# A change to a kernel

A Trainium2 kernel in Tile for eight cores. Each change is traced through the code before it is run; then its result is given, and at the end why.

## The reference

~~~python
import jax, jax.numpy as jnp
from jax import lax
import numpy as np
D_MODEL = 1024
BATCH = 1
SEQ = 1024
DEPTH = 1
CHUNK = 64
Q_BLOCK = 128
HEAD_DIM = 64
FOX_HEADS = 8
SB_HEADS = 8
FOX_WIDTH = FOX_HEADS * HEAD_DIM
SB_WIDTH = SB_HEADS * HEAD_DIM
MIX_WIDTH = FOX_WIDTH + SB_WIDTH
IN_SPLITS = (FOX_WIDTH, FOX_WIDTH, FOX_WIDTH, FOX_WIDTH, FOX_HEADS,
             SB_WIDTH, SB_WIDTH, SB_WIDTH, SB_WIDTH)
IN_WIDTH = 4 * FOX_WIDTH + FOX_HEADS + 4 * SB_WIDTH
DEEPNORM_ALPHA = (2.0 * DEPTH) ** 0.25
DEEPNORM_BETA = (8.0 * DEPTH) ** -0.25
LN_EPS = 1e-5
kernel_name = "hybrid_fox_stickbreaking_deepnorm_adaln"
def _layer_norm(x, gain=None, bias=None):
    xf = x.astype(jnp.float32)
    mu = jnp.mean(xf, axis=-1, keepdims=True)
    var = jnp.mean(jnp.square(xf - mu), axis=-1, keepdims=True)
    y = (xf - mu) * lax.rsqrt(var + LN_EPS)
    if gain is not None:
        y = y * gain.astype(jnp.float32) + bias.astype(jnp.float32)
    return y
def _split_columns(h):
    outs, off = [], 0
    for w in IN_SPLITS:
        outs.append(h[..., off:off + w])
        off += w
    return outs
def _to_heads(t, n_heads):
    b, s, _ = t.shape
    return t.reshape(b, s, n_heads, HEAD_DIM).transpose(0, 2, 1, 3)
def _from_heads(t):
    b, h, s, d = t.shape
    return t.transpose(0, 2, 1, 3).reshape(b, s, h * d)
def _fox_block(q, k, v, f_q, f_k, q_pos, k_pos):
    scale = HEAD_DIM ** -0.5
    s = jnp.einsum('bhqd,bhkd->bhqk', q, k).astype(jnp.float32) * scale
    s = s + (f_q[..., :, None] - f_k[..., None, :])
    causal = k_pos[None, :] <= q_pos[:, None]
    s = jnp.where(causal, s, -jnp.inf)
    p = jax.nn.softmax(s, axis=-1)
    return jnp.einsum('bhqk,bhkd->bhqd', p.astype(v.dtype), v)
def _stick_breaking_block(q, k, v, q_pos, k_pos):
    scale = HEAD_DIM ** -0.5
    z = jnp.einsum('bhqd,bhkd->bhqk', q, k).astype(jnp.float32) * scale
    strict = k_pos[None, :] < q_pos[:, None]
    log_beta = jax.nn.log_sigmoid(z)
    log_keep = jnp.where(strict, jax.nn.log_sigmoid(-z), 0.0)
    later = lax.cumsum(log_keep, axis=3, reverse=True) - log_keep
    w = jnp.where(strict, jnp.exp(log_beta + later), 0.0)
    return jnp.einsum('bhqk,bhkd->bhqd', w.astype(v.dtype), v)
def setup_float32(seed: int = 0) -> dict:
    key = jax.random.key(0)
    ks = jax.random.split(key, 16)
    x = jax.random.normal(ks[0], (BATCH, SEQ, D_MODEL), jnp.float32)
    c = jax.random.normal(ks[1], (BATCH, D_MODEL), jnp.float32)
    w_ada = jax.random.normal(ks[2], (DEPTH, D_MODEL, 3 * D_MODEL), jnp.float32) * (0.5 * D_MODEL ** -0.5)
    b_ada = 0.02 * jax.random.normal(ks[3], (DEPTH, 3 * D_MODEL), jnp.float32)
    col_scale = []
    for idx, w in enumerate(IN_SPLITS):
        is_value = idx in (2, 6)
        col_scale.append(jnp.full((w,), DEEPNORM_BETA if is_value else 1.0, jnp.float32))
    col_scale = jnp.concatenate(col_scale)
    w_in = jax.random.normal(ks[4], (DEPTH, D_MODEL, IN_WIDTH), jnp.float32) * (D_MODEL ** -0.5) * col_scale
    b_f = 2.0 + 0.5 * jax.random.normal(ks[5], (DEPTH, FOX_HEADS), jnp.float32)
    w_out = jax.random.normal(ks[6], (DEPTH, MIX_WIDTH, D_MODEL), jnp.float32) * (MIX_WIDTH ** -0.5) * DEEPNORM_BETA
    ln_g = 1.0 + 0.02 * jax.random.normal(ks[7], (DEPTH, D_MODEL), jnp.float32)
    ln_b = 0.02 * jax.random.normal(ks[8], (DEPTH, D_MODEL), jnp.float32)
    return {"x": x, "c": c, "w_ada": w_ada, "b_ada": b_ada, "w_in": w_in, "b_f": b_f,
            "w_out": w_out, "ln_g": ln_g, "ln_b": ln_b}
def reference_float32(x, c, w_ada, b_ada, w_in, b_f, w_out, ln_g, ln_b):
    dtype = x.dtype
    seq = x.shape[1]
    n_blocks = seq // Q_BLOCK
    pos = jnp.arange(seq, dtype=jnp.int32)
    for layer in range(DEPTH):
        mod = jax.nn.silu(c) @ w_ada[layer] + b_ada[layer]
        shift = mod[:, :D_MODEL]
        scale = mod[:, D_MODEL:2 * D_MODEL]
        gate = mod[:, 2 * D_MODEL:]
        u = (_layer_norm(x) * (1.0 + scale[:, None, :].astype(jnp.float32))
             + shift[:, None, :].astype(jnp.float32)).astype(dtype)
        h = u @ w_in[layer]
        fq, fk, fv, fg, ff, sq, sk, sv, sg = _split_columns(h)
        log_f = jax.nn.log_sigmoid(ff.astype(jnp.float32) + b_f[layer].astype(jnp.float32))
        f_cum = jnp.cumsum(log_f, axis=1).transpose(0, 2, 1)
        fq, fk, fv = _to_heads(fq, FOX_HEADS), _to_heads(fk, FOX_HEADS), _to_heads(fv, FOX_HEADS)
        sq, sk, sv = _to_heads(sq, SB_HEADS), _to_heads(sk, SB_HEADS), _to_heads(sv, SB_HEADS)
        fox_out, sb_out = [], []
        for i in range(n_blocks):
            qs, ke = i * Q_BLOCK, (i + 1) * Q_BLOCK
            q_pos, k_pos = pos[qs:ke], pos[:ke]
            fox_out.append(_fox_block(fq[:, :, qs:ke], fk[:, :, :ke], fv[:, :, :ke],
                                      f_cum[:, :, qs:ke], f_cum[:, :, :ke], q_pos, k_pos))
            sb_out.append(_stick_breaking_block(sq[:, :, qs:ke], sk[:, :, :ke], sv[:, :, :ke],
                                                q_pos, k_pos))
        y_fox = _from_heads(jnp.concatenate(fox_out, axis=2)) * jax.nn.silu(fg)
        y_sb = _from_heads(jnp.concatenate(sb_out, axis=2)) * jax.nn.silu(sg)
        y = jnp.concatenate([y_fox, y_sb], axis=-1) @ w_out[layer]
        resid = DEEPNORM_ALPHA * x.astype(jnp.float32) + gate[:, None, :].astype(jnp.float32) * y.astype(jnp.float32)
        x = _layer_norm(resid, ln_g[layer], ln_b[layer]).astype(dtype)
    return x
_drawn_inputs = setup_float32
def setup_float32(seed=0):
    import zlib
    import numpy as np
    out = dict(_drawn_inputs(seed))
    spreads = {}
    factors = {'b_ada': 8.0, 'b_f': 64.0, 'ln_g': 8.19, 'ln_b': 8.56}
    for name, (base, spread) in spreads.items():
        noise = np.random.default_rng([zlib.crc32(name.encode()), seed]).standard_normal(out[name].shape)
        drawn = base * np.exp(spread * noise) if base else spread * noise
        out[name] = __import__('jax').numpy.asarray(drawn.astype(out[name].dtype))
    for name, factor in factors.items():
        out[name] = (out[name] * factor).astype(out[name].dtype)
    return out
def setup_inputs():
    return {k: jnp.asarray(v).astype(jnp.bfloat16) for k, v in setup_float32(0).items()}
def reference(**inputs):
    out = reference_float32(**{k: v.astype(jnp.float32) for k, v in inputs.items()})
    return jax.tree.map(lambda v: v.astype(jnp.bfloat16), out)
~~~

## The kernel

This version passes the check below.

~~~python
import contextlib
from concourse import mybir
import concourse.bass as bass
from concourse import dve_ops
from concourse.libnrt import PhysicalAddress, get_dma_mask_from_physical, logical_to_physical_core_id
F32 = mybir.dt.float32
BF = mybir.dt.bfloat16
AF = mybir.ActivationFunctionType
ALU = mybir.AluOpType
ALPHA = 2.0 ** 0.25
EPS = 1e-5
NEG = -1e30
GROUPS = [list(range(8))]
PIECES = [(0, 512), (512, 768), (768, 1024)]
def input_shard_spec():
    cores = ("core_a", "core_b", "hbm")
    return {"c": (None, cores), "w_ada": (None, cores, None), "x": (None, cores, None)}
def kernel(tc, ins, outs):
    nc = tc.nc
    ET = mybir.EngineType
    with contextlib.ExitStack() as es:
        sb = es.enter_context(tc.sbuf_pool(name="sb", bufs=1))
        pa = es.enter_context(tc.psum_pool(name="pa", bufs=2))
        pb = es.enter_context(tc.psum_pool(name="pb", bufs=3))
        pc = es.enter_context(tc.psum_pool(name="pc", bufs=1))
        es.enter_context(tc.manual_schedule(engines={ET.PE, ET.Activation, ET.DVE, ET.SP, ET.Pool}))
        _body(tc, nc, ins, outs[0], sb, pa, pb, pc, es)
def _body(tc, nc, ins, out, sb, pa, pb, pc, es):
    x, c, w_ada, b_ada = ins["x"], ins["c"], ins["w_ada"], ins["b_ada"]
    w_in, b_f, w_out = ins["w_in"], ins["b_f"], ins["w_out"]
    ln_g, ln_b = ins["ln_g"], ins["ln_b"]
    V, A, G, PE, SP = nc.vector, nc.scalar, nc.gpsimd, nc.tensor, nc.sync
    def T(shape, dt, name):
        return sb.tile(shape, dt, name=name)
    def PA(name, dt=F32):
        return pa.tile([128, 2, 512], dt, name=name, tag="A")
    def PB(name, dt=F32):
        return pb.tile([128, 512], dt, name=name, tag="B")
    def PC(name, dt=F32):
        return pc.tile([128, 512], dt, name=name, tag="C")
    def after(ins_, on):
        tc.add_manual_dep(ins_.ins, on.ins.name,
                          mybir.DependencyInfo(mybir.DependencyClass.Sync, mybir.DependencyReason.DATA), reason="queue order")
    def mm(out_, lhsT, rhs, start, stop=True, skip=False, **kw):
        return PE.matmul(out_, lhsT=lhsT, rhs=rhs, start=start, stop=stop, skip_group_check=skip, **kw)
    ccol = T([128, 1], BF, "ccol")
    A.dma_start(out=ccol[:], in_=c[0:1, :].rearrange("o p -> p o"))
    xm = T([128, 1024], BF, "xm")
    for i in range(2):
        SP.dma_start(out=xm[:, i * 512:(i + 1) * 512], in_=x[0, :, i * 512:(i + 1) * 512])
    wa = T([128, 3072], BF, "wa")
    A.dma_start(out=wa[:, 1024:2048], in_=w_ada[0, :, 1024:2048])
    bada = T([24, 128], BF, "bada")
    A.dma_start(out=bada[:], in_=b_ada[0].rearrange("(t p) -> t p", p=128))
    W = T([128, 8, 513], BF, "W")
    goff = {0: (0, 2056), 1: (512, 2568), 2: (1536, 3592), 3: (1024, 3080)}
    def loadw(g, eng, id_):
        return [eng.dma_start(
            out=W[:, :, g * 128 + s * 64: g * 128 + (s + 1) * 64],
            in_=w_in[0, :, bass.ds(id_ * 64 + goff[g][s], 64)].rearrange("(t p) c -> p t c", p=128)) for s in range(2)]
    pid = SP.partition_id()
    loadw(3, SP, pid)
    SP.dma_start(out=W[:, :, 512:513], in_=w_in[0, :, bass.ds(pid + 2048, 1)].rearrange("(t p) c -> p t c", p=128))
    loadw(0, SP, pid)
    pieces = []
    for i, (a0, a1) in enumerate(PIECES):
        R = (a1 - a0) // 8
        nt = 128 // R
        pieces.append(dict(i=i, a0=a0, a1=a1, w=a1 - a0, h=a0 // 512, nj=a1 // 128, R=R, nt=nt, cw=1024 // nt,
                           Y=T([128, a1 - a0], BF, f"Y{i}"), ya=T([128, 8, R], BF, f"ya{i}"),
                           gat=T([128, 8, 1024 // nt], BF, f"gat{i}")))
    allcol = T([128, 8, 8], F32, "allcol")
    allsh = T([128, 8, 8], F32, "allsh")
    xd = nc.dram_tensor("xd", [8, 128, 1024], BF)
    allgate = T([128, 8, 8], F32, "allgate")
    uT = [T([128, 8, 2, 128], BF, f"uT{h}") for h in range(4)]
    gat2 = T([128, 8, 256], BF, "gatx")
    gat3 = T([128, 8, 512], BF, "gaty")
    gat4 = T([128, 8, 256], BF, "gatz")
    bufs = [allcol, allgate] + uT + [p["ya"] for p in pieces] + [p["gat"] for p in pieces] + [gat2, gat3, gat4, allsh, xd]
    SH, XD = len(bufs) - 2, len(bufs) - 1
    idb = T([128, 128], BF, "idb")
    G.memset(idb[:], 0.0)
    G.affine_select(idb[:], idb[:], pattern=[[-1, 128]], compare_op=ALU.not_equal, fill=1.0, base=0, channel_multiplier=1)
    mh = T([128, 1], F32, "mh")
    G.memset(mh[:], -0.5)
    cx = es.enter_context(tc.collective(replica_groups=GROUPS, shared_outs=[b_[:] for b_ in bufs], sems=len(bufs) + 1))
    def exchange(k, src, **pat):
        n_ = cx.remote_dma_broadcast_einops(bufs[k][:] if not 2 <= k < 6 else bufs[k][:].rearrange("p r t s -> p r (t s)"),
                                            src, remote_sem=cx.sems[k], **pat)
        return lambda: cx.wait_inc(cx.sems[k], n_, acquire=[bufs[k][:]])
    wrm = T([128, 512], BF, "wrm")
    V.memset(wrm[:], 0.0)
    qa = T([128, 1024], BF, "qa")
    ka = T([128, 1024], BF, "ka")
    qf = T([128, 1024], BF, "qf")
    kf = T([128, 1024], BF, "kf")
    qs = T([128, 1024], BF, "qs")
    ks = T([128, 1024], BF, "ks")
    VV = T([128, 8, 128], BF, "VV")
    for t_ in (ks[0:64, :], qf[64:128, :], kf[64:128, :]):
        V.memset(t_, 0.0)
    def warm(n, name):
        d_ = PA(name)[:, 0, :]
        for _ in range(n):
            mm(d_, wrm[:, 0:128], wrm[:], True)
    th = T([128, 1], F32, "th")
    cs = T([128, 1], BF, "cs")
    A.activation(th[:], ccol[:], AF.Tanh, scale=0.5)
    ones64 = T([128, 64], BF, "ones64")
    G.memset(ones64[:], 1.0)
    selS = T([128, 8, 32], BF, "selS")
    G.memset(selS[:], 1.0)
    G.affine_select(selS[:], selS[:], pattern=[[1, 8], [-1, 32]], compare_op=ALU.is_gt, fill=0.0, base=0, channel_multiplier=0)
    ML = T([128, 8, 128], BF, "ML")
    NL = T([128, 8, 128], BF, "NL")
    ctri = T([128, 128], F32, "ctri")
    onesf = T([128, 128], F32, "onesf")
    idf = T([128, 128], F32, "idf")
    selN = T([128, 128], BF, "selN")
    for t_, v_ in ((ML, 0.0), (NL, 0.0)):
        G.memset(t_[:].rearrange("p a b -> p (a b)").bitcast(F32), v_)
    for t_, v_ in ((ctri, 1.0), (onesf, 1.0), (idf, 0.0)):
        G.memset(t_[:], v_)
    G.memset(selN[64:96, :], 0.0)
    G.memset(selN[96:128, :], 1.0)
    st = T([128, 2, 6], F32, "st")
    mv = T([128, 2], F32, "mv")
    for i in range(2):
        V.bn_stats(st[:, i, :], xm[:, i * 512:(i + 1) * 512])
    V.scalar_tensor_tensor(cs[:], th[:], 1.0, ccol[:], op0=ALU.add, op1=ALU.mult)
    V.bn_aggr(mv[:], st[:].rearrange("p a b -> p (a b)"))
    ve1 = T([128, 1], F32, "ve1")
    rs1 = T([128, 1], F32, "rs1")
    V.tensor_scalar(ve1[:], mv[:, 1:2], EPS, None, op0=ALU.add)
    G.tensor_tensor(rs1[:], ve1[:], mh[:], op=ALU.pow)
    pm = PC("pm")
    for j in range(8, 16):
        mm(pm[:, j:j + 1], wa[:, j * 128:(j + 1) * 128], cs[:], j == 8, skip=True)
    warm(2, "warmt")
    nmr = T([128, 1], F32, "nmr")
    xn = T([128, 1024], BF, "xn")
    xnT = [T([128, 256], BF, f"xnT{h}") for h in range(4)]
    V.scalar_tensor_tensor(nmr[:], mv[:, 0:1], -1.0, rs1[:], op0=ALU.mult, op1=ALU.mult)
    A.activation(xn[:, 512:1024], xm[:, 512:1024], AF.Identity, bias=nmr[:, 0:1], scale=rs1[:, 0:1])
    V.tensor_scalar(xn[:, 0:256], xm[:, 0:256], mv[:, 0:1], rs1[:, 0:1], op0=ALU.subtract, op1=ALU.mult)
    colS, colH, colG = (T([128, 8], F32, f"col{k}") for k in range(3))
    colop = V.tensor_scalar(colS[:], pm[:, 8:16], 0.5, None, op0=ALU.mult)
    V.tensor_scalar(xn[:, 256:512], xm[:, 256:512], mv[:, 0:1], rs1[:, 0:1], op0=ALU.subtract, op1=ALU.mult)
    rcv_col = exchange(0, colS[:], repeat="R p f -> S p R f")
    rcv_u = []
    for h in range(4):
        tp = PB(f"tp{h}", BF)
        for t in range(2):
            PE.transpose(tp[:, t * 128:(t + 1) * 128], xn[:, (h * 2 + t) * 128:(h * 2 + t + 1) * 128], idb[:])
        ev = V.tensor_copy(xnT[h][:], tp[:, 0:256])
        rcv_u.append(exchange(2 + h, xnT[h][:], repeat="R p f -> S p R f"))
        if h == 0:
            after(SP.dma_start(out=wa[:, 0:1024], in_=w_ada[0, :, 0:1024]), ev)
    tpc = PC("tpc", BF)
    PE.transpose(tpc[:, 0:24], bada[:], idb[0:24, 0:24])
    bT = T([128, 24], F32, "bT")
    V.tensor_copy(bT[:], tpc[:, 0:24])
    def xrows():
        xf = xd.rearrange("r p c -> (r p) c")
        for p in pieces:
            R, cw = p["R"], p["cw"]
            for e in range(p["nt"]):
                SP.dma_start(out=p["xr"][e * R:(e + 1) * R, :], in_=xf[bass.ds(pid * R + p["a0"], R), e * cw:(e + 1) * cw])
    rcv_col()
    for r_ in rcv_u:
        r_()
    msum = T([128, 16], F32, "msum")
    V.tensor_reduce(msum[:, 8:16], allcol[:].rearrange("p r j -> p j r"), axis=mybir.AxisListType.X, op=ALU.add)
    sc1 = T([128, 8], F32, "sc1")
    V.scalar_tensor_tensor(sc1[:], msum[:, 8:16], 1.0, bT[:, 8:16], op0=ALU.add, op1=ALU.add)
    shT = T([128, 8], BF, "shT")
    Wm = T([128, 8, 513], BF, "Wm")
    def scalew(lo, hi, ts=range(8)):
        return [V.tensor_scalar(Wm[:, t, lo:hi], W[:, t, lo:hi], sc1[:, t:t + 1], None, op0=ALU.mult) for t in ts]
    bias = T([128, 3], F32, "bias")
    def biasof(gk):
        bp = PC(f"bp{gk}")
        for t in range(8):
            mm(bp[:, 0:1], W[:, t, gk * 128:(gk + 1) * 128], shT[:, t:t + 1], t == 0, t == 7)
        V.tensor_copy(bias[:, gk:gk + 1], bp[:, 0:1])
    warm(5, "warm1")
    scalew(384, 513)
    scq = scalew(0, 128)
    for ins_ in loadw(1, SP, pid):
        after(ins_, scq[4])
    bfc = T([128, 1], BF, "bfc")
    SP.dma_start(out=bfc[:], in_=b_f[0:1, bass.ds(pid, 1)].to_broadcast([128, 1]))
    marks = {}
    wo = T([128, 8, 1024], BF, "wo")
    lng, lnb = {}, {}
    for p in pieces:
        i, R, nt, cw = p["i"], p["R"], p["nt"], p["cw"]
        p["xr"] = T([128, cw], BF, f"xr{i}")
        if R not in lng:
            lng[R] = T([128, cw], BF, f"lng{R}")
            lnb[R] = T([128, cw], BF, f"lnb{R}")
    wv = w_out[0].rearrange("(s r d) c -> s d r c", s=2, d=64)
    def late():
        after(SP.dma_start(out=wa[:, 2048:3072], in_=w_ada[0, :, 2048:3072]), marks["colH"])
        loadw(2, SP, pid)
        SP.dma_start(out=wo[0:64, :, :], in_=wv[0])
    def later():
        after(SP.dma_start(out=wo[64:128, :, :], in_=wv[1]), marks["colG"])
        for R in lng:
            nt, cw = 128 // R, 1024 * R // 128
            for e in range(nt):
                SP.dma_start(out=lng[R][e * R:(e + 1) * R, :], in_=ln_g[0:1, e * cw:(e + 1) * cw].to_broadcast([R, cw]))
                SP.dma_start(out=lnb[R][e * R:(e + 1) * R, :], in_=ln_b[0:1, e * cw:(e + 1) * cw].to_broadcast([R, cw]))
    def shift():
        V.tensor_reduce(msum[:, 0:8], allsh[:].rearrange("p r j -> p j r"), axis=mybir.AxisListType.X, op=ALU.add)
        V.tensor_tensor(shT[:], msum[:, 0:8], bT[:, 0:8], op=ALU.add)
    vb = T([128, 129], F32, "vb")
    qs8 = T([128, 1], F32, "qs8")
    def biases():
        bp = PC("bp")
        for t in range(8):
            mm(bp[:, 0:129], shT[:, t:t + 1].to_broadcast([128, 128]), W[:, t, 384:513], t == 0, skip=True)
        for t in range(8):
            mm(bp[:, 132:133], W[:, t, 0:128], shT[:, t:t + 1], False, skip=True)
        V.tensor_copy(vb[:], bp[:, 0:129])
        V.tensor_copy(bias[:, 0:1], bp[:, 132:133])
        V.tensor_scalar(qs8[:], bias[:, 0:1], 0.125, None, op0=ALU.mult)
    mF = T([128, 128], BF, "mF")
    mS = T([128, 128], BF, "mS")
    idn = T([128, 128], BF, "idn")
    hA = T([128, 128], BF, "hA")
    hB = T([128, 128], BF, "hB")
    ntri = T([128, 128], BF, "ntri")
    pairM = {R: T([128, 128], F32, f"pairM{R}") for R in lng}
    pairN = {R: T([128, 128], F32, f"pairN{R}") for R in lng}
    epc = {R: T([128, 1], F32, f"epc{R}") for R in lng}
    V.memset(qs[0:64, :], 0.0)
    for R, m_ in epc.items():
        V.memset(m_[:], EPS / (ALPHA * ALPHA) * 1024 * R / 128)
    zer = T([128, 8], F32, "zer")
    V.memset(zer[:], 0.0)
    nlx = T([128, 8], F32, "nlx")
    V.memset(nlx[:, 0:1], 0.0)
    V.memset(ML[:, :, 98:101], -1.0)
    V.memset(NL[:, :, 96:98], 1.0)
    for t_, v_ in [(idn, 0.0), (hA, 0.0), (hB, 0.0), (mF, 0.0), (mS, 0.0), (ntri, -1.0)] + [(m_, 0.0) for m_ in pairM.values()]:
        V.memset(t_[:], v_)
    ks8 = ks[0:32, :].rearrange("p (b k) -> p b k", b=8)
    G.affine_select(ks8, ks8, pattern=[[-1, 8], [0, 128]], compare_op=ALU.not_equal, fill=-1.0, base=0, channel_multiplier=1)
    G.affine_select(ctri[:], ctri[:], pattern=[[1, 128]], compare_op=ALU.is_ge, fill=0.0, base=0, channel_multiplier=-1)
    G.affine_select(idn[:], idn[:], pattern=[[-1, 128]], compare_op=ALU.not_equal, fill=-1.0, base=0, channel_multiplier=1)
    G.affine_select(selN[96:128, :], selN[96:128, :], pattern=[[0, 128]], compare_op=ALU.is_ge, fill=0.0, base=-2, channel_multiplier=1)
    G.affine_select(selN[96:128, :], selN[96:128, :], pattern=[[0, 128]], compare_op=ALU.is_ge, fill=0.0, base=4, channel_multiplier=-1)
    tpre = T([128, 1], F32, "tpre")
    A.activation(tpre[:], mh[:], AF.Softplus)
    BIG, SM, HU = 1e25, 1e-10, 1e12
    pm2 = PC("pm2")
    def shiftcol():
        for j in range(8):
            mm(pm2[:, j:j + 1], wa[:, j * 128:(j + 1) * 128], cs[:], j == 0, skip=True)
        marks["colH"] = V.tensor_scalar(colH[:], pm2[:, 0:8], 0.5, None, op0=ALU.mult)
        return exchange(SH, colH[:], repeat="R p f -> S p R f")
    def put(t_, base, cm, fill, op=ALU.not_equal, step=1):
        G.affine_select(t_, t_, pattern=[[step, 128]], compare_op=op, fill=fill, base=base, channel_multiplier=cm)
    put(hA[0:64, :], 0, -2, BIG)
    put(hA[0:64, :], -1, -2, 1.0)
    put(hB[0:64, :], 1, 2, -HU, ALU.is_ge, -1)
    put(hB[0:64, :], -1, -2, -SM)
    put(hA[64:128, :], 0, -2, 1.0)
    put(hA[64:128, :], -1, -2, BIG)
    put(hB[64:128, :], -1, -2, -HU, ALU.is_ge, 1)
    put(hB[64:128, :], -1, -2, -SM)
    vp = [PB(f"vp{b}") for b in range(3)]
    def vmm(ts):
        for sti in range(8):
            b, i = divmod(sti, 3)
            for t in ts:
                mm(vp[b][:, i * 129:(i + 1) * 129], uT[t // 2][:, sti, t % 2, :], Wm[:, t, 384:513], t == 0 and i == 0, skip=True)
    QK0 = PA("qk0")
    def qk0(ts):
        for t in ts:
            for h in range(2):
                mm(QK0[:, h, :], Wm[:, t, 0:128], uT[t // 2][:, 4 * h:4 * h + 4, t % 2, :], t == 0, t == 7)
    def scaleact(lo, hi, ts):
        for t in ts:
            A.activation(Wm[:, t, lo:hi], W[:, t, lo:hi], AF.Identity, scale=sc1[:, t:t + 1])
    negb = T([128, 1], F32, "negb")
    for tq in range(4):
        vmm(range(2 * tq, 2 * tq + 2))
        if tq == 2:
            shiftcol()()
            late()
        qk0(range(2 * tq, 2 * tq + 2))
    scalew(128, 256, range(4))
    scaleact(128, 256, range(4, 8))
    shift()
    biases()
    V.scalar_tensor_tensor(negb[:], bfc[:], -1.0, vb[:, 128:129], op0=ALU.mult, op1=ALU.subtract)
    nlf = T([128, 8], F32, "nlf")
    for b in range(3):
        n = 3 if b < 2 else 2
        v3 = vp[b][:, 0:n * 129].rearrange("p (a b) -> p a b", b=129)
        A.activation(nlf[:, b * 3:b * 3 + n], v3[:, :, 128], AF.Softplus, bias=negb[:], scale=-1.0)
    def vadd(b):
        n = 3 if b < 2 else 2
        v3 = vp[b][:, 0:n * 129].rearrange("p (a b) -> p a b", b=129)
        V.tensor_tensor(VV[:, b * 3:b * 3 + n, :], v3[:, :, 0:128],
                        vb[:, 0:128].rearrange("p (o c) -> p o c", o=1).to_broadcast([128, n, 128]), op=ALU.add)
    V.tensor_tensor_scan(nlx[:, 1:8], nlf[:, 0:7], zer[:, 0:7], 0.0, op0=ALU.add, op1=ALU.add)
    vadd(0)
    vadd(1)
    vadd(2)
    k0 = PA("k0")
    kt = {0: k0[:, 0, :]}
    def kmm(h, ts):
        if h not in kt:
            kt[h] = PC("k1")[:]
        for t in ts:
            mm(kt[h], Wm[:, t, 128:256], uT[t // 2][:, 4 * h:4 * h + 4, t % 2, :], t == 0, t == 7)
    G.affine_select(mF[:], mF[:], pattern=[[1, 128]], compare_op=ALU.is_ge, fill=NEG, base=0, channel_multiplier=-1)
    G.affine_select(mS[:], mS[:], pattern=[[1, 128]], compare_op=ALU.is_gt, fill=NEG, base=0, channel_multiplier=-1)
    G.affine_select(ntri[:], ntri[:], pattern=[[-1, 128]], compare_op=ALU.is_ge, fill=0.0, base=0, channel_multiplier=1)
    G.affine_select(idf[:], idf[:], pattern=[[-1, 128]], compare_op=ALU.not_equal, fill=1.0, base=0, channel_multiplier=1)
    idr = T([128, 128], mybir.dt.float32r, "idr")
    G.tensor_copy(idr[:], idf[:])
    def nfrow(h):
        np_ = PB(f"nr{h}")
        for b in range(4):
            mm(np_[:, b * 128:(b + 1) * 128], NL[:, 4 * h + b, :], idb[:], True)
        (A.copy if h == 0 else V.tensor_copy)(kf[96:101, h * 512:(h + 1) * 512], np_[96:101, :])
    nfb = T([128, 1024], F32, "nfb")
    def nfbc(h):
        nbp = PB(f"nbp{h}")
        mm(nbp[:], selN[64:128, :], kf[64:128, h * 512:(h + 1) * 512], True)
        A.copy(nfb[:, h * 512:(h + 1) * 512], nbp[:])
    kmm(0, range(8))
    A.activation(qa[:, 512:1024], QK0[:, 1, :], AF.Identity, bias=qs8[:, 0:1], scale=0.125)
    A.activation(qa[:, 0:512], QK0[:, 0, :], AF.Identity, bias=qs8[:, 0:1], scale=0.125)
    ms = k0[:, 1, :]
    for gk in (1, 2):
        for t in range(8):
            mm(ms[:, gk - 1:gk], W[:, t, gk * 128:(gk + 1) * 128], shT[:, t:t + 1], gk == 1 and t == 0, skip=True)
    for j in range(8):
        mm(ms[:, 2 + j:3 + j], wa[:, (16 + j) * 128:(17 + j) * 128], cs[:], False, skip=True)
    marks["colG"] = V.tensor_scalar(colG[:], ms[:, 2:10], 0.5, None, op0=ALU.mult)
    V.tensor_copy(bias[:, 1:3], ms[:, 0:2])
    A.activation(ka[:, 0:512], kt[0], AF.Identity, bias=bias[:, 1:2])
    rcv_gate = exchange(1, colG[:], repeat="R p f -> S p R f")
    later()
    G.tensor_copy(qf[0:64, :], qa[0:64, :])
    G.tensor_copy(qs[64:128, :], qa[64:128, :])
    nfp = PB("nfp")[:, 0:8]
    mm(nfp, ctri[:], nlf[:], True, False)
    mm(nfp, onesf[:], nlx[:], False, True)
    r1 = T([128, 8], F32, "nr1")
    r2 = T([128, 8], F32, "nr2")
    V.tensor_copy(NL[:, :, 98], nfp)
    V.tensor_tensor(r1[:], nfp, NL[:, :, 98], op=ALU.subtract)
    V.tensor_copy(NL[:, :, 99], r1[:])
    V.tensor_tensor(r2[:], r1[:], NL[:, :, 99], op=ALU.subtract)
    V.tensor_copy(NL[:, :, 100], r2[:])
    kmm(1, range(0, 4))
    scalew(256, 384, range(4))
    nfrow(0)
    nfrow(1)
    kmm(1, range(4, 8))
    V.tensor_scalar(ka[:, 512:1024], kt[1], bias[:, 1:2], None, op0=ALU.add)
    gsum = T([128, 8], F32, "gsum")
    gT = T([128, 8], BF, "gT")
    gall = T([128, 1024], BF, "gall")
    wg = T([128, 8, 4, 258], BF, "wg")
    wsum = T([128, 8], F32, "wsum")
    def gatev():
        rcv_gate()
        V.tensor_reduce(gsum[:], allgate[:].rearrange("p r j -> p j r"), axis=mybir.AxisListType.X, op=ALU.add)
        V.tensor_tensor(gsum[:], gsum[:], bT[:, 16:24], op=ALU.add)
        V.tensor_scalar(gT[:], gsum[:], 0.5 / ALPHA, None, op0=ALU.mult)
    def gateall():
        gtp = PA("gtp")
        for r in range(8):
            mm(gtp[:, r // 4, (r % 4) * 128:(r % 4 + 1) * 128], gT[:, r:r + 1].to_broadcast([128, 128]), idb[:], True)
        A.copy(gall[:], gtp[:].rearrange("p a b -> p (a b)"))
        for t_ in [p["gat"] for p in pieces] + [gat2, gat3, gat4]:
            G.memset(t_[:].rearrange("p r c -> p (r c)").bitcast(F32), 0.0)
        for R, m_ in pairM.items():
            nt = 128 // R
            for k in range(-(nt - 1), nt):
                G.affine_select(m_[:], m_[:], pattern=[[-1, 128]], compare_op=ALU.not_equal, fill=1.0 / 1024, base=k * R, channel_multiplier=1)
            G.tensor_scalar(pairN[R][:], m_[:], -1.0, None, op0=ALU.mult)
    def wgv(rs_):
        for r in rs_:
            V.custom_op(dve_ops.TENSOR_TENSOR_REDUCE, out=wg[:, r, :, 0:256], in0=wo[:, r, :].rearrange("p (e c) -> p e c", e=4),
                        in1=gall[:].rearrange("p (e c) -> p e c", e=4), s0=0.0, s1=1.0, accum_out=wsum[:, r:r + 1])
    def wgp(r):
        G.tensor_tensor(wg[:, r, :, 0:256], wo[:, r, :].rearrange("p (e c) -> p e c", e=4),
                        gall[:].rearrange("p (e c) -> p e c", e=4), op=ALU.mult)
    def wga(r):
        wj = T([128, 4, 256], BF, f"wj{r}")
        A.activation(wj[:], wg[:, r, :, 0:256], AF.Identity, accum_out=wsum[:, r:r + 1])
    def wgm():
        V.tensor_scalar(wg[:, :, :, 256], wsum[:].rearrange("p (r o) -> p r o", o=1).to_broadcast([128, 8, 4]), -1.0 / 1024, None, op0=ALU.mult)
    def xsums(*ps):
        for p in ps:
            p["xs"] = T([128, 1], F32, f"xs{p['i']}")
            xj = T([128, p["cw"]], BF, f"xj{p['i']}")
            A.activation(xj[:], p["xr"][:], AF.Identity, accum_out=p["xs"][:])
    gb = [T([128, 512], F32, f"gb{h}") for h in range(2)]
    gs = [T([128, 512], F32, f"gs{h}") for h in range(2)]
    gp = {}
    def gmm(h, ts):
        if ts[0] == 0:
            gp[h] = PC(f"gp{h}")
        for t in ts:
            mm(gp[h][:], Wm[:, t, 256:384], uT[t // 2][:, 4 * h:4 * h + 4, t % 2, :], t == 0, t == 7)
        if ts[-1] == 7:
            if h == 0:
                A.activation(gb[h][:], gp[h][:], AF.Identity, bias=bias[:, 2:3])
            else:
                V.tensor_scalar(gb[h][:], gp[h][:], bias[:, 2:3], None, op0=ALU.add)
    L = {}
    mcol = T([128, 8, 2], F32, "mcol")
    junk = [T([128, 512], BF, f"junk{i}") for i in range(2)]
    def first(*two):
        zt = PA(f"z1_{two[0][2]}_{two[0][3]}")
        act = []
        for n_, (i, kc, h, j) in enumerate(two):
            n1 = min(512, (i + 1) * 128 - kc * 512)
            q0, q1 = max(j * 128, h * 512), (h + 1) * 512
            n2 = q1 - q0
            sp = PB(f"s1_{i}_{kc}")
            zp = zt[:, n_, :]
            mm(sp[:, 0:n1], qa[0:64, i * 128:(i + 1) * 128], ka[0:64, kc * 512:kc * 512 + n1], True)
            mm(zp[:, 0:n2], ka[64:128, j * 128:(j + 1) * 128], qa[64:128, q0:q1], True)
            if kc * 512 + n1 == (i + 1) * 128:
                mm(sp[:, n1 - 128:n1], hA[0:64, :], hB[0:64, :], False, skip=True)
            if q0 == j * 128:
                mm(zp[:, 0:128], hA[64:128, :], hB[64:128, :], False, skip=True)
            s0 = -3.0e38 if kc == 0 else mcol[:, i, 0:1]
            V.custom_op(dve_ops.TENSOR_TENSOR_REDUCE_ADD_MAX, out=junk[kc][:, 0:n1], in0=sp[:, 0:n1], in1=nfb[:, kc * 512:kc * 512 + n1],
                        s0=s0, s1=1.0, accum_out=mcol[:, i, kc:kc + 1])
            act.append((h, j, n2, zp))
        for h, j, n2, zp in act:
            L[(h, j)] = T([128, n2], BF, f"L_{h}_{j}")
            A.activation(L[(h, j)][:], zp[:, 0:n2], AF.Softplus)
    def msplit(h):
        m = mcol[:, 4 * h:4 * h + 4, h]
        r1_ = T([128, 4], F32, f"r1_{h}")
        mlv = ML[:, 4 * h:4 * h + 4, :]
        V.tensor_copy(mlv[:, :, 96], m)
        V.tensor_tensor(r1_[:], m, mlv[:, :, 96], op=ALU.subtract)
        V.tensor_copy(mlv[:, :, 97], r1_[:])
    def mrow(h, eng=A.copy):
        mp = PB(f"mp{h}")
        for b in range(4):
            mm(mp[:, b * 128:(b + 1) * 128], ML[:, 4 * h + b, :], idn[:], True)
        eng(qf[96:101, h * 512:(h + 1) * 512], mp[96:101, :])
    def suffix(h, eng=A.copy):
        sp = PB(f"suf{h}")
        js = list(range(0 if h == 0 else 1, 4 * h + 4))
        started = set()
        for j in js:
            lo = max(j * 128 - h * 512, 0)
            for e in range(2):
                l2 = max(lo, e * 256)
                if l2 < (e + 1) * 256:
                    mm(sp[e * 64:e * 64 + 32, l2 - e * 256:256], selS[:, j, :], L[(h, j)][:, l2 - lo:(e + 1) * 256 - lo],
                       e not in started, skip=True, tile_position=(0, e * 64))
                    started.add(e)
        for e in range(2):
            eng(qs[0:8, h * 512 + e * 256:h * 512 + (e + 1) * 256], sp[e * 64:e * 64 + 8, 0:256])
    p0 = [(0, 0, 0, 3), (1, 0, 0, 2), (2, 0, 0, 1), (3, 0, 0, 0)]
    p1 = [(4, 0, 1, 0), (4, 1, 1, 7), (5, 0, 1, 1), (5, 1, 1, 6), (6, 0, 1, 2), (6, 1, 1, 5), (7, 0, 1, 3), (7, 1, 1, 4)]
    nfbc(0)
    first(p0[0], p0[1])
    nfbc(1)
    scalew(256, 384, range(4, 8))
    gatev()
    G.tensor_copy(kf[0:64, :], ka[0:64, :])
    G.tensor_copy(ks[64:128, :], ka[64:128, :])
    exchange(XD, xm[:], repeat="R p f -> S R p f")()
    xrows()
    gmm(0, range(0, 4))
    first(p0[2], p0[3])
    msplit(0)
    gmm(0, range(4, 8))
    first(p1[0], p1[1])
    gateall()
    first(p1[2], p1[3])
    wgv(range(0, 1))
    suffix(0)
    first(p1[4], p1[5])
    mrow(0)
    gmm(1, range(0, 4))
    first(p1[6], p1[7])
    msplit(1)
    def scores(p, j):
        i, h = p["i"], p["h"]
        q0, q1 = max(j * 128, p["a0"]), p["a1"]
        n = q1 - q0
        diag = q0 == j * 128
        if j == 0:
            p["ofs"] = PB(f"ofs{i}")
            p["shared"] = p is pieces[1]
            p["rs"] = p["ofs"][:, 256:512] if p["shared"] else PB(f"rs{i}")[:, :]
        sp = PA(f"se_{i}_{j}")
        lo = q0 - max(j * 128, h * 512)
        mm(sp[:, 0, 0:n], kf[:, j * 128:(j + 1) * 128], qf[:, q0:q1], True)
        mm(sp[:, 1, 0:n], ks[:, j * 128:(j + 1) * 128], qs[:, q0:q1], True)
        mm(sp[:, 1, 0:n], ntri[:], L[(h, j)][:, lo:lo + n], False, skip=True)
        if diag and p is pieces[-1]:
            mm(sp[:, 0, 0:128], idb[:], mF[:], False, skip=True)
            mm(sp[:, 1, 0:128], idb[:], mS[:], False, skip=True)
        Pw = T([128, 2, n], BF, f"Pw_{i}_{j}")
        A.activation(Pw[:], sp[:, :, 0:n], AF.Exp)
        if diag and p is not pieces[-1]:
            G.affine_select(Pw[:, :, 0:128], Pw[:, :, 0:128], pattern=[[-1, 2], [1, 128]], compare_op=ALU.is_ge, fill=0.0,
                            base=0, channel_multiplier=-1)
        p[j] = Pw
    def pv(p, j, part):
        Pw = p[j]
        lo, wd = max(j * 128, p["a0"]) - p["a0"], p["w"]
        ofs, rs = p["ofs"], p["rs"]
        if part == 0:
            for b in range(lo // 128, wd // 128):
                mm(rs[:, b:b + 1], Pw[:, 0, b * 128 - lo:(b + 1) * 128 - lo], ones64[:, 0:1], not p.get("rsopen"), skip=True)
                p["rsopen"] = True
            return
        st_ = j == 0 and not p["shared"]
        mm(ofs[0:64, lo:wd], VV[:, j, 0:64], Pw[:, 0, :], st_, skip=True)
        mm(ofs[64:128, lo:wd], VV[:, j, 64:128], Pw[:, 1, :], st_, skip=True)
    def fin1(p):
        i, nb = p["i"], p["w"] // 128
        rc = p["rc"] = T([128, nb], mybir.dt.float32r if p is pieces[-1] else F32, f"rc{i}")
        hl = p["rhl"] = T([128, 2, nb], BF, f"rhl{i}")
        with nc.allow_low_precision(reason="the second part carries the rest"):
            V.reciprocal(rc[:], p["rs"][:, 0:nb])
            if p is pieces[-1]:
                return
            V.reciprocal(hl[:, 0, :], p["rs"][:, 0:nb])
        V.tensor_tensor(hl[:, 1, :], rc[:], hl[:, 0, :], op=ALU.subtract)
    def fin2(p):
        i, wd, h = p["i"], p["w"], p["h"]
        rb = p["rs"]
        for b in range(wd // 128):
            ob = rb[0:64, b * 128:(b + 1) * 128]
            if p is pieces[-1]:
                mm(ob, p["rc"][:, b:b + 1].to_broadcast([128, 64]), idr[:], True)
                continue
            for z in range(2):
                mm(ob, p["rhl"][:, z, b:b + 1].to_broadcast([128, 64]), idb[:], z == 0, z == 1)
        if p["shared"]:
            return
        fin3(p)
    def fin3(p):
        i, wd, h, rb = p["i"], p["w"], p["h"], p["rs"]
        go = p["a0"] - h * 512
        gg = gs[h]
        if p is pieces[-1]:
            V.tensor_tensor(p["Y"][:], p["ofs"][:, 0:wd], gg[:, go:go + wd], op=ALU.mult)
            p["last"] = V.tensor_tensor(p["Y"][0:64, :], rb[0:64, 0:wd], p["Y"][0:64, :], op=ALU.mult)
        else:
            V.tensor_tensor(gg[0:64, go:go + wd], rb[0:64, 0:wd], gg[0:64, go:go + wd], op=ALU.mult)
            V.tensor_tensor(p["Y"][:], p["ofs"][:, 0:wd], gg[:, go:go + wd], op=ALU.mult)
        exchange(6 + i, p["Y"][:].rearrange("p (s f) -> p s f", s=8), rearrange="R P S F -> S P R F")()
    def outproj(p, mid=None):
        i, R, nt, cw = p["i"], p["R"], p["nt"], p["cw"]
        op = p["op"] = PB(f"op{i}") if p is pieces[-1] else PC(f"op{i}")
        pl = pieces[-1]
        vt = p["vt"] = pl["rs"][:, 500:503] if p is pieces[0] else PA(f"vt{i}")[:, 0, 0:3]
        tiles = [(slice(e * R, (e + 1) * R), dict(skip=True, tile_position=(0, e * R))) for e in range(nt)]
        wide = cw == 512
        mn = p["mn"] = vt[:, 1:2] if wide else op[:, 256:257]
        for rows, kw in tiles:
            mm(op[rows, 0:cw], idb[:, rows], p["xr"][:], True, **kw)
        def small():
            fresh = p is not pieces[0] or not pl.get("rsopen")
            if p is pieces[0]:
                pl["rsopen"] = True
            for rows, kw in tiles:
                mm(vt[rows, 0:1], pairM[R][:, rows], epc[R][:], fresh, **kw)
                mm(mn[rows, 0:1], pairN[R][:, rows], p["xs"][:], False, **kw)
        if not wide:
            small()
        for n_, r in enumerate((0, 1, 2, 3, 4, 5, 7, 6)):
            if n_ == 4 and mid is not None:
                mid()
            for e, (rows, kw) in enumerate(tiles):
                if wide:
                    mm(op[rows, 0:512], p["ya"][:, r, :], wg[:, r, 2 * e:2 * e + 2, 0:256], False, **kw)
                else:
                    mm(op[rows, 0:257], p["ya"][:, r, :], wg[:, r, e, 0:257], False, **kw)
        p["small"] = small
    def outmean(p):
        R, nt, mn = p["R"], p["nt"], p["mn"]
        p["small"]()
        if p is pieces[0]:
            for r in range(8):
                for e in range(nt):
                    mm(mn[e * R:(e + 1) * R, :], p["ya"][:, r, :], wg[:, r, 0, 256:257], False, skip=True, tile_position=(0, e * R))
    def ln2a(p):
        ln2n(p)
        ln2q(p)
    def ln2n(p):
        i = p["i"]
        nm = p["nm"] = T([128, 1], F32, f"nm{i}")
        (V.tensor_copy if p is pieces[0] else A.copy)(nm[:], p["mn"])
    def ln2q(p):
        i, cw, op, nm = p["i"], p["cw"], p["op"], p["nm"]
        sq = T([128, cw], F32, f"sq{i}")
        s2 = p["s2"] = T([128, 1], F32, f"sxx{i}")
        A.activation(sq[:], op[:, 0:cw], AF.Square, bias=nm[:, 0:1], accum_out=s2[:])
    def ln2t(p):
        t1 = p["t1"] = T([128, p["cw"]], F32, f"t1{p['i']}")
        V.scalar_tensor_tensor(t1[:], p["op"][:, 0:p["cw"]], p["nm"][:, 0:1], lng[p["R"]][:], op0=ALU.add, op1=ALU.mult)
    def ln2v(p):
        R = p["R"]
        for e in range(p["nt"]):
            rows = slice(e * R, (e + 1) * R)
            mm(p["vt"][rows, 0:1], pairM[R][:, rows], p["s2"][:], False, skip=True, tile_position=(0, e * R))
    def ln2r(p):
        i, vt = p["i"], p["vt"]
        rs2 = p["rs2"] = T([128, 1], F32, f"rs2{i}")
        va = T([128, 1], F32, f"va{i}")
        if p is pieces[0]:
            V.tensor_copy(va[:], vt[:, 0:1])
            G.tensor_tensor(rs2[:], va[:], mh[:], op=ALU.pow)
        else:
            A.activation(va[:], vt[:, 0:1], AF.Sqrt)
            V.reciprocal(rs2[:], va[:])
    def ln2b(p):
        i, R, cw = p["i"], p["R"], p["cw"]
        res = p["res"] = T([128, cw], BF, f"res{i}")
        V.scalar_tensor_tensor(res[:], p["t1"][:], p["rs2"][:, 0:1], lnb[R][:], op0=ALU.mult, op1=ALU.add)
    def own(p):
        for k_, t_, rows, _ in p["parts"]:
            V.tensor_copy(bufs[k_][rows, 0, :], p["res"][rows, :])
    def store(p, dep=None):
        R, nt = p["R"], p["nt"]
        ov = out[0, p["a0"]:p["a1"], :].rearrange("(r w) (e c) -> e w r c", r=8, e=nt)
        for e in range(nt):
            src = p["parts"][-1][1] if e >= nt // 2 else p["gat"]
            d_ = SP.dma_start(out=ov[e], in_=src[e * R:(e + 1) * R, :, :])
            if dep is not None:
                after(d_, dep)
    def stores():
        with tc.If(pid == 0):
            store(pieces[0], pieces[-1]["last"])
            store(pieces[1])
            store(pieces[2])
    def gather(p, when=0):
        parts = [x_ for x_ in p["parts"] if x_[3] == when]
        kept, res = p is not pieces[0], p["res"]
        for arm in tc.SwitchCoreId([mybir.EngineType.Pool], n=128):
            rank = arm.logical % 8
            phys = [logical_to_physical_core_id(arm.logical - rank + r, arm.node_id_4, trn_type="TRN2") for r in range(8)]
            mine = bin(get_dma_mask_from_physical(arm.pa.phys, phys[0])).count("1")
            for k_, t_, rows, _ in parts if rank or not kept else []:
                cx.remote_dma(bufs[k_][rows, rank, :], res[rows, :], remote_sem=cx.sems[k_], local_sem=cx.sems[len(bufs)],
                              pid=PhysicalAddress.from_phys(phys[0]).pnc, routing_id=arm.pa.rid,
                              dma_engine_mask=get_dma_mask_from_physical(arm.pa.phys, phys[0]))
            if rank == 0:
                n_ = sum(bin(get_dma_mask_from_physical(q, phys[0])).count("1") for q in phys[kept:])
                for k_, t_, rows, _ in parts:
                    cx.wait_inc(cx.sems[k_], n_, acquire=[bufs[k_][:]])
            if p is pieces[-1]:
                cx.wait_inc(cx.sems[len(bufs)], mine * sum(len(q["parts"]) for q in (pieces if rank else pieces[:1])), block_collective=True)
    def tanhs(h):
        tg = T([128, 512], F32, f"tg{h}")
        A.activation(tg[:], gb[h][:], AF.Tanh, scale=0.5)
        V.scalar_tensor_tensor(gs[h][:], tg[:], 1.0, gb[h][:], op0=ALU.add, op1=ALU.mult)
    lo_, hi_ = slice(0, 64), slice(64, 128)
    pA, pB, pC = pieces
    pA["parts"] = [(9, pA["gat"], lo_, 0), (13, gat3, hi_, 0)]
    pB["parts"] = [(10, pB["gat"], lo_, 0), (14, gat4, hi_, 0)]
    pC["parts"] = [(11, pC["gat"], lo_, 0), (12, gat2, hi_, 0)]
    units = [(p, j) for p in pieces for j in range(p["nj"])]
    todo, pre = {}, {}
    def at(idx, f, *a_):
        todo.setdefault(idx, []).append((f, a_))
    at(0, gmm, 1, range(4, 8))
    at(0, wgv, range(1, 2))
    at(1, mrow, 1, V.tensor_copy)
    at(1, suffix, 1, V.tensor_copy)
    at(2, tanhs, 0)
    at(2, wgv, range(2, 3))
    at(3, wgp, 7)
    at(5, wgv, range(3, 4))
    at(8, wgv, range(4, 5))
    at(9, wgv, range(5, 6))
    at(11, wga, 7)
    at(12, xsums, pA)
    at(12, wgv, range(6, 7))
    at(12, wgm)
    at(12, tanhs, 1)
    at(12, xsums, pB, pC)
    idx = 0
    while idx < len(units) + 2 or any(k >= idx for k in todo):
        if idx < len(units):
            scores(*units[idx])
        if idx % 2 == 1:
            us = [u for u in (idx - 3, idx - 2) if 0 <= u < len(units)]
            for f, a_ in pre.pop(idx, []):
                f(*a_)
            for u in us:
                pv(*units[u], 0)
                if units[u][1] == units[u][0]["nj"] - 1 and not units[u][0]["shared"]:
                    fin1(units[u][0])
            for u in us:
                if 0 <= u < len(units):
                    p, j = units[u]
                    pv(p, j, 1)
                    if j == p["nj"] - 1:
                        if p["shared"]:
                            fin1(p)
                        tail = p is pieces[-1]
                        if not p["shared"]:
                            at(idx if tail else idx + 2, fin2, p)
                        if tail:
                            sqw = T([128, 1], F32, "sqw")
                            A.activation(sqw[:], mh[:], AF.Sqrt, scale=-1.0)
                            at(idx, outproj, pB)
                            at(idx, ln2a, pB)
                            at(idx, ln2t, pB)
                            at(idx, outproj, pC, lambda: ln2v(pB))
                            at(idx, ln2r, pB)
                            at(idx, ln2a, pC)
                            at(idx, ln2b, pB)
                            at(idx, ln2t, pC)
                            at(idx, ln2v, pC)
                            at(idx, ln2r, pC)
                            at(idx, own, pB)
                            at(idx, gather, pB)
                            at(idx, ln2b, pC)
                            at(idx, own, pC)
                            at(idx, gather, pC)
                            at(idx, stores)
                        elif p is pieces[0]:
                            at(idx + 7, outproj, p, lambda: fin2(pieces[1]))
                            at(idx + 7, outmean, p)
                            at(idx + 7, ln2n, p)
                            at(idx + 7, fin3, pieces[1])
                            at(idx + 8, ln2q, p)
                            pre[idx + 10] = [(ln2v, (p,))]
                            at(idx + 10, ln2r, p)
                            at(idx + 10, ln2t, p)
                            at(idx + 10, ln2b, p)
                            at(idx + 10, gather, p)
        for f, a_ in todo.pop(idx, []):
            f(*a_)
        idx += 1
~~~

## The check

Each version is built for the chip and then run in the instruction-level simulator with its race detector on. The run must end, and the outputs must be finite and agree with the reference within bounds. A version can fail by a data race, a semaphore race, a deadlock, NaN or inf, wrong values, a read of memory that it has not written, or a refusal by the build. The simulator fills memory that was never written with NaN and refuses most reads of bytes that still belong to an earlier tile. Tile gives a tile its slot at its first write; tiles of one tag take their slots in the order in which the code first writes them, while other ready work may be reordered; a deadlock over slots is found when the kernel is built.

## Change 1, to the kernel above

~~~diff
--- before.py
+++ after.py
@@ -694,12 +694,13 @@
     at(12, wgm)
     at(12, tanhs, 1)
     at(12, xsums, pB, pC)
+    batches = {3: (0, 1), 5: (2, 3), 8: (4, 5, 6), 11: (7, 8, 9), 14: (10, 11, 12), 17: (13, 14, 15), 19: (16, 17)}
     idx = 0
     while idx < len(units) + 2 or any(k >= idx for k in todo):
         if idx < len(units):
             scores(*units[idx])
-        if idx % 2 == 1:
-            us = [u for u in (idx - 3, idx - 2) if 0 <= u < len(units)]
+        if idx in batches:
+            us = batches[idx]
             for f, a_ in pre.pop(idx, []):
                 f(*a_)
             for u in us:
~~~

### Trace

1. The diff has one file and two edits in the last loop.
   - It adds a dict `batches` mapping a trip index to a tuple of unit numbers.
   - It replaces `if idx % 2 == 1:` and the computed pair `us` with `if idx in batches:` and `us = batches[idx]`. This moves trips at which `pv` runs, and the trips at which `pre.pop(idx, [])` is consulted. The buffers reached are the `Pw` tiles, the tag B tiles `ofs*`/`rs*`, and whatever `pre` holds. No tile, shape or semaphore is added.

2. Unit numbering. `PIECES` gives `nj` = 4, 6 and 8, so units 0-3 belong to pA, 4-9 to pB and 10-17 to pC, 18 in all. The loop runs `idx` 0 to 19. The old pairs were 3:(0,1), 5:(2,3), 7:(4,5), 9:(6,7), 11:(8,9), 13:(10,11), 15:(12,13), 17:(14,15), 19:(16,17). The new tuples cover 0..17 once each, in order.

3. Is every `Pw` made before its `pv`? `scores(*units[idx])` runs first in each trip. At `idx` 8 unit 6 is the newest used, at 14 unit 12, at 17 unit 15, and at 19 unit 17. Each is at least two trips old, and every `Pw_{i}_{j}` is its own tile, so holding it longer takes no shared slot. Closed by `p[j] = Pw` and its unique name.

4. Can tag B (three slots) deadlock? First writes: `rs0`, `ofs0` at trip 3 and `ofs1` at trip 8 (formerly 7). pA ends at trip 5 as before, so `fin2`/`fin3` come at trip 7 and read the last of `ofs0` and `rs0`. At trip 12, `outproj(pA)` and `outmean` make the first write of `rs2` (as `vt`), with `ofs1` still live until `fin3(pB)`; `ofs2` follows at trip 14. That is at most three live: `ofs1`, `rs2`, `ofs2`. `op1` takes tag C and `op2` takes tag B only at trip 19, after `ofs1` is done. No cycle appears.

5. Are the finishing calls still in order? Unit 9 is pB's last and is in the batch at 11, as before, so `fin1(pB)` precedes `fin2(pieces[1])` in the `mid` of trip 12. Unit 17 is at trip 19, so the tail calls land there too. Flags in the `rs2` bank: `small` sets `pl["rsopen"] = True` at 12, and `pv` part 0 at 14 therefore does not start, leaving column 500 alone. For pB the first part 0 still starts the bank and the `ofs` matmuls use `st_` false. These hold.

6. What sits in `pre`? When pA's last unit is handled, `idx` is 5, so `pre[idx + 10] = [(ln2v, (p,))]` writes key 15. The old condition held at 15, since 15 is odd. The keys of `batches` are 3, 5, 8, 11, 14, 17, 19; 15 is absent. Is it fetched elsewhere? The only reader is `for f, a_ in pre.pop(idx, []):`, inside `if idx in batches:`, with the exact index. At 14 and 17 it pops nothing. Key 15 stays, and `ln2v(pA)` is never issued. The loop condition looks at `todo` only, so nothing objects.

7. What does the missing call change? `ln2v` adds `pairM` times `s2`, the squared deviations, to `p["vt"][rows, 0:1]`. `todo` is popped on every trip, so at 15 `ln2r(pA)`, `ln2t`, `ln2b` and `gather` still run. `vt[:, 0:1]` was written by `small`: `pairM` times `epc`, that is nt · (1/1024) · EPS/ALPHA² · 1024·R/128, and since nt·R = 128 this is EPS/ALPHA² ≈ 7.07e-6. It is written memory, so no NaN.
   Then `G.tensor_tensor(rs2[:], va[:], mh[:], op=ALU.pow)` gives about 376 in place of 1/sqrt(var + eps), with var of order 1. `ln2b` multiplies `t1` by it. Rows 0-511 leave a few hundred times too large, yet finite and well within bf16.

8. Do other failures follow? `s2` of pA merely loses its reader. The waits in `gather(pA)` count the DMAs of `parts`, all still sent, so no semaphore starves. pB and pC call `ln2v` through `mid` and `at(idx, ln2v, pC)`, so their rows are unaffected. For PSUM, the Trainium skill's page on PSUM calls two engines on one bank and quadrant at once a collision; the reads and writes of `rs2` are on one tracked tile, and dropping a matmul adds no access.

9. Weighing: slots, semaphores and `Pw` order close. The lost `ln2v(pA)` is certain on every schedule and hits half the output with finite, grossly scaled values. The forecast is wrong values.

Verdict before the run: it gives wrong values (chance of passing: 2 in 100).

### Result

The version gave wrong values.

~~~text
AssertionError: relative error 2.657201e+02 > 2e-2
assert 265.7201294591365 < 0.02
~~~

## Trying a fix

Steps 6 and 7 found this fault: key 15 of `pre` is never popped, so `ln2v(pA)` is lost. The reported relative error 265.72 against the limit 0.02 fits their factor of about 376 on half the rows. The pop must run every trip.

~~~diff
--- before.py
+++ after.py
@@ -700,8 +700,8 @@
         if idx < len(units):
             scores(*units[idx])
+        for f, a_ in pre.pop(idx, []):
+            f(*a_)
         if idx in batches:
             us = batches[idx]
-            for f, a_ in pre.pop(idx, []):
-                f(*a_)
             for u in us:
                 pv(*units[u], 0)
~~~

At trip 15 `ln2v(pA)` again follows `scores` and precedes `ln2r(pA)`, adding the squared deviations to column 500 of `rs2`. The batches stay as changed. The `pv` sums at trip 14 neither start the bank nor touch that column, and at most three tag B tiles are live. The remaining risk is a second fault from the later first writes of `ofs1` and `ofs2` that wrong values hid; it looks small. Chance of passing: 94 in 100.

The patched version passed the check.

The run confirms that the patched version builds and agrees with the reference; it was not run on a chip. The patch cures the fault: `ln2v(pA)` is issued again at trip 15, before `ln2r(pA)`. It adds no wait beyond those that this call needs and gives up no part of the batches. Queueing `ln2v` with `at(idx + 10, ln2v, p)` ahead of `ln2r` would be another place to mend, untested here.

## Why change 1 failed

The rule is in the code: a callback filed under a trip number runs only if that very trip reaches the pop. Before the change `if idx % 2 == 1:` protected it, since the key, 5 + 10, is odd; nothing tied that key to the batches of `pv`. The two matmuls of the dropped call, one per `rows` slice, are absent from the program, so rows 0-511 would be wrong on a chip too.

The trace in hindsight. Step 6 decided it, by comparing key 15 with the keys of `batches`; step 7's arithmetic recounts correctly and fits the message.

One false statement stands in step 6: "The loop condition looks at `todo` only". It also tests `idx < len(units) + 2`, that is `idx` below 20. Neither half looks at `pre`, so the finding stands. Step 4 is loose in naming `outproj(pA)` beside `outmean`: pA is `wide`, so `outproj` skips `small()`, and the first write of `rs2` comes from the `small` that `outmean` calls; the trip, 12, is right.

The pass of the patched version, which keeps the new batches whole, bears out the slot count of step 4 and the order of step 5: the batches by themselves bring no deadlock, race or wrong value in this check.

To carry over. When a change replaces the condition that decides on which loop trips a block runs, list every callback queued under a trip index and check that its exact key is still among the trips that reach the pop.
